# A change to a kernel

A Trainium2 kernel in raw Bass. Each change is traced through the code before it is run; then its result is given, and at the end why.

## The inputs

From the reference program:

~~~python
D_MODEL = 1024
BATCH = 1
SEQ = 512
DEPTH = 2
GRID_W = 64
CTX_LEN = 256
N_EVEN = (DEPTH + 1) // 2
N_ODD = DEPTH // 2
NORM_EPS = 1e-6
N_MOD = 6
SSD_WIDTH = D_MODEL
SSD_HEAD_DIM = 64
SSD_HEADS = SSD_WIDTH // SSD_HEAD_DIM
SSD_STATE = 128
SSD_GROUPS = 2
SSD_CONV = 3
SSD_CHUNK = 128
SSD_XBC = SSD_WIDTH + 2 * SSD_GROUPS * SSD_STATE
DT_PROJ_SCALE = 0.1
HY_WIDTH = D_MODEL
HY_SHORT = 3
HY_BANDS = 16
HY_EMB = 1 + 2 * HY_BANDS
HY_FFN = 64
HY_FAST_DECAY = 0.3
HY_SLOW_DECAY = 1.5
HY_DECAY_TARGET = 1e-2
COL_XBC = SSD_WIDTH
COL_DT = COL_XBC + SSD_XBC
COL_HY = COL_DT + 2 * SSD_HEADS
IN_COLS = COL_HY + 3 * HY_WIDTH
MIX_WIDTH = SSD_WIDTH + HY_WIDTH
ATTN_HEAD_DIM = 64
ATTN_Q_HEADS = 16
ATTN_KV_HEADS = 4
ATTN_GROUP = ATTN_Q_HEADS // ATTN_KV_HEADS
ATTN_Q_WIDTH = ATTN_Q_HEADS * ATTN_HEAD_DIM
ATTN_KV_WIDTH = ATTN_KV_HEADS * ATTN_HEAD_DIM
QKV_COLS = ATTN_Q_WIDTH + 2 * ATTN_KV_WIDTH
ATTN_SCALE = ATTN_HEAD_DIM ** -0.5
WINDOW = 128
ATTN_BLOCK = 128
~~~

The reference program's inputs, by name, type and shape:

~~~text
x: float32 [1, 512, 1024]
c: float32 [1, 1024]
ctx: float32 [1, 256, 1024]
c_ctx: float32 [1024]
ada_w: float32 [2, 1024, 6144]
ada_b: float32 [2, 6144]
norm1_g: float32 [2, 1024]
norm2_g: float32 [2, 1024]
hy_in_w: float32 [1, 1024, 5664]
ssd_conv_w: float32 [1, 3, 1536]
ssd_conv_b: float32 [1, 1536]
ssd_dt_bias: float32 [1, 2, 16]
ssd_a_log: float32 [1, 2, 16]
ssd_d: float32 [1, 16]
ssd_norm_g: float32 [1, 1024]
hy_conv_w: float32 [1, 3, 3072]
hy_conv_b: float32 [1, 3072]
hy_w1: float32 [1, 33, 64]
hy_b1: float32 [1, 64]
hy_w2: float32 [1, 64, 64]
hy_b2: float32 [1, 64]
hy_w3: float32 [1, 64, 64]
hy_b3: float32 [1, 64]
hy_w4: float32 [1, 64, 2048]
hy_freq: float32 [1, 3, 64]
hy_bias: float32 [1, 1024]
hy_out_w: float32 [1, 2048, 1024]
attn_qkv_w: float32 [1, 1024, 1536]
attn_sinks: float32 [1, 16]
attn_out_w: float32 [1, 1024, 1024]
ffn_w_in: float32 [2, 1024, 5632]
ffn_w_out: float32 [2, 2816, 1024]
final_g: float32 [1024]
~~~

## The kernel

This version passes the check below. Parts that the changes do not touch are left out, as marked.

~~~python
import concourse.bass as bass
import numpy as np
from concourse import mybir
from contextlib import ExitStack
D = 1024
LAT, CTX = 512, 256
TOK = LAT + CTX
P = 128
KT = D // P
HEADS, HD, GROUPS, STATE = 16, 64, 2, 128
XBC_BLKS = (D + 2 * GROUPS * STATE) // P
HY_FFN, HY_BANDS = 64, 16
# ... lines 13 to 62 left out
def plan():
    used, turn, out, last = [0, 0, 1], 0, [], None
    for kind, layer, _ in JOBS:
        n = job_blocks(kind)
        if n == 1 and kind != last:
# ... lines 68 to 75 left out
        last = kind
# ... lines 77 to 87 left out
def along(values, i):
    if isinstance(i, int):
# ... lines 90 to 93 left out
class Count:
# ... lines 95 to 104 left out
    def enter(self, i, per):
        self.i, self.per, self.base = i, per, self.n
        if not isinstance(i, int):
# ... lines 108 to 112 left out
def build_kernel(nc, A, out):
# ... lines 114 to 119 left out
    with ctx:
# ... lines 121 to 157 left out
        ACR = part("decay_rows", hn_at, 0, TOK)
        MASKS = part("masks", w_at, spare1 + 1024, 3, P)
        PICK = part("row_picks", w_at, spare1 + 1408, 32)
# ... lines 161 to 238 left out
        PS = ctx.enter_context(nc.psum_tensor("psum", [P, 8, 512], f32))
# ... lines 240 to 249 left out
        def dvec(name, base, i, step=1):
            at = i * step + (_cols[name] + base)
            return V[:, bass.ds(at, 1)] if not isinstance(at, int) else V[:, at:at + 1]
# ... lines 253 to 283 left out
        def at_row(ap, k):
            return ap[:, bass.ds(k, 1), :].rearrange("p a b -> p (a b)")
# ... lines 286 to 362 left out
        def _(pe):
            mm = pe.matmul
# ... lines 365 to 374 left out
            def tiles(gs, acc, b, n, rhs, segs, first, last, by_tile=None):
                s = gs[0] % SLOTS
                for k in range(n):
                    if by_tile:
                        by_tile[0](k)
                    st, en = first and k == 0, last and k == n - 1
                    high, low = rhs(k)
                    for lo, hi in segs:
                        mm(acc[:, lo:hi], WH[:, b, k, :], high[:, lo:hi], start=st, stop=False)
                        mm(acc[:, lo:hi], WL[:, s, HALF * b + k, :], high[:, lo:hi], start=False, stop=False)
                    if by_tile:
                        by_tile[1](k)
                    for lo, hi in segs:
                        ins = mm(acc[:, lo:hi], WH[:, b, k, :], low[:, lo:hi], start=False, stop=en)
# ... lines 389 to 403 left out
            def ada(gs, i):
                for part in range(2):
                    jobs = [g + part for g in gs]
                    s = jobs[0] % SLOTS
                    for b in range(2):
# ... lines 409 to 411 left out
                        for k in range(2):
                            rows = slice(64 * b + 32 * k, 64 * b + 32 * k + 32)
                            ins = mm(PS[rows, 6, :], CS[:, 4 * part + 2 * b + k, :],
# ... lines 415 to 417 left out
            def flips(gs, i):
# ... lines 419 to 422 left out
                for q in range(4):
                    col = along([4 * JOBS[g][2] + 2 * q + 96 * JOBS[g][1] for g in gs], i)
                    dst = PS[:, 7, bass.ds(col, 2)] if not isinstance(col, int) else PS[:, 7, col:col + 2]
                    ins = mm(dst, row[:, q * P:q * P + P], vec("sel", 0, 2), start=True, stop=True)
# ... lines 427 to 430 left out
            def norm_sums(segs=SEGS):
                for k in range(KT):
                    pe.wait_ge(sq_ready, k + 1)
                    for a, b in segs:
                        ins = mm(NP[:, a:b], C[:, ONES, :], T[:, k % 2, a:b], start=k == 0, stop=k == KT - 1)
                    ins.then_inc(sq_mm, 1)
            def norm_sum(n, segs=SEGS):
                tiles = segs[-1][1] // P
                pe.wait_ge(sums_ready, n + 1)
                for t in range(tiles):
                    ins = mm(NS[:, 2 * t:2 * t + 2], T[:, 3, t * P:t * P + P], C[:, ONES, 0:2],
# ... lines 442 to 444 left out
                for t in range(tiles):
                    ins = mm(NP[:, t * P:t * P + P], RS[1][:, 2 * t:2 * t + 1].broadcast_to([P, P]),
# ... lines 447 to 459 left out
            for layer in range(3):
                if layer:
                    pe.wait_ge(mlp_sin, layer)
                for a, b in SEGS:
                    if layer == 0:
                        ins = mm(PSF[0:64, a:b], W1S[0:HY_EMB, :], ZT[0:HY_EMB, a:b], start=True, stop=True)
                    else:
                        ins = mm(PSF[0:64, a:b], WS[0:64, layer - 1, :], HF[0:64, layer - 1, a:b],
# ... lines 468 to 472 left out
            for c in range(2):
                for t in range(6):
# ... lines 475 to 479 left out
                    for j in range(2):
                        ins = mm(PS[:, 2 * (n % 2) + j, :], HF[0:64, 2, t * P:t * P + P],
# ... lines 482 to 485 left out
                def filter_roots():
# ... lines 487 to 490 left out
                    for q in range(8):
                        ins = mm(PS[:, 4, 2 * q:2 * q + 2], SSA[:, q // 4, P * (q % 4):P * (q % 4) + P],
# ... lines 493 to 495 left out
                    for q in range(8):
                        ins = mm(PSF[0:1, 2048 + P * q:2048 + P * q + P], KR[:, 2 * q:2 * q + 1], C[:, IDENT, :],
# ... lines 498 to 501 left out
                for m in range(6):
# ... lines 503 to 510 left out
                    for odd in range(2):
                        ts = (2 * odd, 2 * odd + 1) if f < 2 else (4 + odd,)
                        for t in ts:
                            o = (t * 256 + f * P) if f < 2 else (1024 + (t - 4) * P)
                            ins = mm(PS[:, 2 * (n % 2) + odd, :], C3[:, j, o:o + P], SD[:, j, t, :],
# ... lines 516 to 536 left out
            def spectrum(c, f, j, bank):
                for odd in range(2):
                    ts = (2 * odd, 2 * odd + 1) if f < 2 else (4 + odd,)
                    for t in ts:
                        o = (t * 256 + f * P) if f < 2 else (1024 + (t - 4) * P)
                        ins = mm(PS[:, bank + odd, :], C4[:, j, o:o + P],
# ... lines 543 to 572 left out
            def inverse(j):
# ... lines 574 to 581 left out
                for lat in (True, False):
                    n = 256 if lat else P
                    for odd in range(2):
                        at = (0 if lat else LAT) + odd * n
                        fs = (0, 1) if lat else (4,)
                        for f in fs:
                            o = (f * 512 if lat else 1024) + odd * n
                            up = f + 2 if lat else 5
                            mm(TP[:, at:at + n], KS[:, odd, f, rows], C4[:, 0, o:o + n], start=f == fs[0], stop=False)
                            ins = mm(TP[:, at:at + n], KS[:, odd, up, rows], C4[:, 1, o:o + n], start=False,
# ... lines 592 to 602 left out
                two_blocks([g], 0, hn, between=middle)
                ada([g + 1], 0)
                if n:
                    inverse(2 * n - 1)
            for n in range(4):
                g = AT["z"] + 3 * n
                def middle():
                    if n == 0:
                        inverse(6)
                    flips([g - 2], 0)
                two_blocks([g], 0, hn, between=middle)
                if n == 0:
                    inverse(7)
                ada([g + 1], 0)
            pe.wait_ge(g_ready, 8)
            pe.wait_ge(wdt_lo, 1)
            for k in range(KT):
                for w, moved in ((WDH, HNH0), (WDL, HNH0), (WDH, HNL)):
                    for a, b in SEGS:
                        ins = mm(TP[0:32, a:b], w[:, k, :], moved[:, k, a:b],
                                 start=k == 0 and w is WDH and moved is HNH0, stop=k == KT - 1 and moved is HNL)
            ins.then_inc(dt_mm, 1)
            pe.wait_ge(dt_rows, 1)
            for t in range(6):
                ins = mm(PS[:, 4, 32 * t:32 * t + 32], T[0:32, 0, t * P:t * P + P], C[0:32, IDENT, 0:32],
                         start=True, stop=True)
            ins.then_inc(dt_tok, 1)
            def transposes_x(blk):
                if blk == 0:
                    pe.wait_ge(dta_raw, 1)
                else:
                    pe.wait_ge(xt_copied, blk)
                pe.wait_ge(xs_ready, blk + 1)
                for t in range(6):
                    ins = pe.transpose(TP[:, t * P:t * P + P], XBC[:, blk, t * P:t * P + P], C[:, IDENT, :])
                ins.then_inc(xt_mm, 1)
            for n in range(6):
                two_blocks([AT["xbc"] + n], 0, hn, between=(lambda: flips([AT["xbc"] - 2], 0)) if n == 0 else
                           None if n == 5 else (lambda: transposes_x(2 * n - 2)))
                if n == 5:
                    pe.wait_ge(nac_ready, 1)
                    pe.wait_ge(mods_b, 1)
                    for t in range(6):
                        for q in range(2):
                            ins = mm(NP[32 * q:32 * q + 32, t * P:t * P + P], NAC[:, 32 * t:32 * t + 32], C[:, IDENT, :],
                                     start=True, stop=True)
                    ins.then_inc(rows_at, 1)
                    transposes_x(8)
                if n:
                    transposes_x(2 * n - 1)
                if n == 2:
                    pe.wait_ge(dt_a, 1)
                    for d in range(2):
                        mm(PS[:, 6, 192 * 0 + 96 * d:96 * d + 96].rearrange("p (t h) -> p t h", t=6),
                           C[:, KGTJ if d == 0 else KLTJ, :], DTA[:, :, 16 * d:16 * d + 16], start=True, stop=True)
                    mm(PS[:, 6, 192:384], C[:, ONES, :], DTS[:, 192:384], start=True, stop=True)
                    for d in range(2):
                        ins = mm(PS[:, 7, 272:464].rearrange("p (t h) -> p t h", t=6)[:, :, 16 * d:16 * d + 16],
                                 C[:, LE if d == 0 else GE, :], DTA[:, :, 16 * d:16 * d + 16], start=True, stop=True)
                    ins.then_inc(dec_mm, 1)
            pe.wait_ge(xs_ready, 12)
            pe.wait_ge(dec_ready, 1)
            pe.wait_ge(mods_b, 1)
            pe.wait_ge(xt_copied, 10)
            for u in range(2):
                pe.wait_ge(pair_free[u], uses(u, AT["out0"]))
            def at_least(sem_, value):
                if not (isinstance(value, int) and value <= 0):
                    pe.wait_ge(sem_, value)
            def products_cb(s, d, t):
                pe.wait_ge(s_bst, s + 1)
                at_least(s_cbm, s)
                for g in range(2):
                    ins = mm(PS[:, 5, g * P:g * P + P], BST[d][:, g, :],
                             XBC[:, 10 + g, bass.ds(t * P, P)], start=True, stop=True)
                ins.then_inc(s_cb, 1)
            def segs(s, d, t, b):
                at_least(s_exp, s * 4 + (b - 1))
                r = b % 2
                mm(PS[:, r, :].rearrange("p (h c) -> p h c", h=4), MASKS[:, 0, :],
# ... lines 683 to 690 stand in the diff
                for h in range(HEADS):
                    k, e = divmod(h, 2)
                    c = 16 * d + h
                    ins = mm(PS[64 * e:64 * e + 64, 2 + k // 4, P * (k % 4):P * (k % 4) + P],
                             PICK[0:64, c:c + 1].bitcast(f32).broadcast_to([64, 64]),
                             ACR[0:64, bass.ds(t * P, P)].bitcast(f32), start=True, stop=True)
                ins.then_inc(s_e, 1)
            def carried(s, d, t, half):
                at_least(s_yadd, s * 2 + (half - 1))
                at_least(s_stf, s * 2 + (half - 3))
                for k in range(4):
                    ins = mm(PS[:, 6 + half, k * P:k * P + P], HST[:, d, 512 * half + P * k:512 * half + P * k + P],
                             XBC[:, 10 + half, bass.ds(t * P, P)], start=True, stop=True)
                ins.then_inc(s_z, 1)
            def heads(s, d, b):
                if b == 0:
                    pe.wait_ge(s_xdt, s + 1)
                if b in (0, 2):
                    pe.wait_ge(s_ze, s * 2 + (b // 2 + 1))
                pe.wait_ge(s_mc, s * 4 + (b + 1))
                r = b % 2
                for h in range(4 * b, 4 * b + 4):
                    hh = h - 4 * b
                    acc = PSF[64 * (h % 2):64 * (h % 2) + 64, 3072 + P * (h // 2):3072 + P * (h // 2) + P]
                    ins = mm(acc, XDT[d][:, 64 * h:64 * h + 64], LB[:, r, hh * P:hh * P + P], start=True, stop=True)
                ins.then_inc(s_y, 1)
            def states(s, d, g):
                if g == 0:
                    pe.wait_ge(s_xde, s + 1)
                at_least(s_stf, s * 2 + g)
                mm(PS[:, 4, :], BST[d][:, 2 + g, :], XDE[:, 512 * g:512 * g + 512], start=True, stop=True) \
                    .then_inc(s_st, 1)
            def turn(s0, chunks, last):
                for d in range(2):
                    s = s0 + d
                    t, after = chunks[d + 1], chunks[d + 2]
                    more = not (last and d == 1)
                    before = (not (isinstance(s, int) and s == 0)) and not (last and d == 1)
                    heads(s, d, 0)
                    segs(s, d, t, 2)
                    carried(s, d, t, 1)
                    heads(s, d, 1)
                    if before:
                        states(s - 1, 1 - d, 1)
                    segs(s, d, t, 3)
                    if more:
                        products_cb(s + 1, 1 - d, after)
                    heads(s, d, 2)
                    if more:
                        spread_decay(s + 1, 1 - d, after)
                        segs(s + 1, 1 - d, after, 0)
                        carried(s + 1, 1 - d, after, 0)
                    heads(s, d, 3)
                    if more:
                        segs(s + 1, 1 - d, after, 1)
                    if not last:
                        states(s, d, 0)
            pe.wait_ge(rows_split, 1)
            spread_decay(0, 0, 4)
            segs(0, 0, 4, 0)
            products_cb(0, 0, 4)
            segs(0, 0, 4, 1)
            pe.wait_ge(st_zero, 1)
            carried(0, 0, 4, 0)
            chunk_turns(pe, turn, True)
            mixed = lambda k: ((YGH[:, 1, k, :], YGL[1][:, k, :]) if k < KT else
                               (YGH[:, 0, k - KT, :], YGL[0][:, k - KT, :]))
            mixed_waits = waits(mix_hi, 0, mix_lo, 0)
            half_ready([G0], 0, 0)
            first = pair(pair_ready([G0], 0, 0))
            tiles([G0], first, 0, KT, mixed, SEGS, True, False, mixed_waits)
            norm_sums()
            half_ready([G0], 0, 1)
            tiles([G0], first, 1, KT, lambda k: mixed(KT + k), SEGS, False, True,
                  [lambda k, wait=wait: wait(KT + k) for wait in mixed_waits])
            def res_block(name, rhs, segs=SEGS, by_tile=None, skip=0):
                def body(gs, i, r):
                    if isinstance(r, int) and r < skip:
                        return
                    one_block(gs, i, rhs, segs, by_tile if len(gs) == 1 and isinstance(r, int) and r == 0 else None)
# ... lines 771 to 773 left out
            def feed_forward(layer, n, segs):
                norm_sum(n, segs)
                for half in range(2):
                    name = f"{layer}{half}"
                    def up(gs, i, r):
                        ready = half == 0 and isinstance(r, int) and r == 0
# ... lines 780 to 788 left out
            def rotated(b, n):
# ... lines 790 to 792 left out
                mm(PS[:, 6, :], C[:, ROT, :], T[:, b, 0:LAT], start=True, stop=True).then_inc(q_rot, 1)
# ... lines 794 to 799 left out
            for t in range(6):
                acc = PSF[:, 2048 + 256 * t:2048 + 256 * t + 256] if t < 4 else PS[:, 7, 256 * (t - 4):256 * (t - 3)]
                for k in range(KT):
# ... lines 803 to 805 left out
                    mm(acc, h, wh, start=k == 0, stop=False)
                    prev = mm(acc, h, wl, start=False, stop=False)
                    ins = mm(acc, l, wh, start=False, stop=k == KT - 1)
# ... lines 809 to 816 left out
            def score_pair(p):
# ... lines 818 to 820 left out
                for c, (at0, at1, key) in enumerate(cuts):
                    for e in range(2):
# ... lines 823 to 825 left out
                        ins = mm(PSF[:, 1024 * e + at0:1024 * e + at1], QT[rows, 2 * g + j, b * P:b * P + P],
# ... lines 827 to 838 left out
            def values(item, part):
# ... lines 840 to 846 left out
                for t in range(0, 2) if part == 0 else range(2, nt):
                    kt = lo + t if t < nl else 4 + t - nl
                    for e in range(2):
                        heads_e = PT[item % 2].rearrange("p (j e) c -> p j e c", e=2)[:, :, e, t * P:t * P + P]
                        ins = mm(PS[64 * e:64 * e + 64, 6, 0:256].rearrange("p (j c) -> p j c", j=2),
# ... lines 852 to 854 left out
            def spread_sums(item):
# ... lines 856 to 858 left out
                for h in range(4):
                    j, e = divmod(h, 2)
                    ins = mm(PS[64 * e:64 * e + 64, 7, j * P:j * P + P],
                             REC[:, 4 * item + h:4 * item + h + 1].broadcast_to([P, 64]), C[:, IDENT, :],
# ... lines 863 to 886 left out
        def _(act):
# ... lines 888 to 901 left out
            act.dma_start(BB[:, :], A["hy_bias"][0:1, 0:512].broadcast_to([P, 512])).then_inc(bias_in, 16)
# ... lines 903 to 1059 left out
            def place_b(s, d, t):
                if not (isinstance(s, int) and s < 2):
                    act.wait_ge(s_st, s * 2 - 2)
                    apart()
                run(BST[d][:, 0:2, :], XBC[:, 8:10, bass.ds(t * P, P)], ACT.Copy)
                run(BST[d][:, 2:4, :], BT[:, bass.ds(t, 1), :, :].rearrange("p a b c -> p (a b) c"),
                    ACT.Copy).then_inc(s_bst, 1)
            def keep_cb(s, d):
                act.wait_ge(s_cb, s + 1)
                if not (isinstance(s, int) and s < 2):
                    act.wait_ge(s_mc, s * 4 - 4)
                run(CBM[:, d, :, :], PS[:, 5, 0:256].rearrange("p (g c) -> p g c", g=2), ACT.Copy).then_inc(s_cbm, 1)
            def spread_exp(s):
                act.wait_ge(s_e, s + 1)
                if not (isinstance(s, int) and s == 0):
                    act.wait_ge(s_zadd, s * 2)
                run(EB, PSF[:, 1024:2048], ACT.Exp).then_inc(s_eexp, 1)
            def turn(s0, chunks, last):
                for d in range(2):
                    s, t = s0 + d, chunks[d + 1]
                    for b in range(4):
                        if b == 3 and not (last and d == 1):
                            place_b(s + 1, 1 - d, chunks[d + 2])
                        act.wait_ge(s_seg, s * 4 + (b + 1))
                        if not (isinstance(s, int) and s == 0 and b < 2):
                            act.wait_ge(s_y, s * 4 + (b - 1))
                        r = b % 2
                        for h in range(4):
                            ins = run(LB[:, r, h * P:h * P + P], PS[:, r, h * P:h * P + P], ACT.Exp,
                                      bias=NAC[:, bass.ds(t * 32 + (16 * d + 4 * b + h), 1)])
                        ins.then_inc(s_exp, 1)
                    if not (last and d == 1):
# ... lines 1092 to 1191 left out
        def _(dve):
# ... lines 1193 to 1209 left out
            def mods(layer, lo, hi):
                ab = V[:, _cols["ada_b"] + 48 * layer + lo:_cols["ada_b"] + 48 * layer + hi]
                return TT(MOD[:, layer, lo:hi, :], MODP[:, layer, lo:hi, :],
                          ab.unsqueeze(2).broadcast_to([P, hi - lo, 2]), ALU.add)
            def gains(which, layer, m, name):
                g = vec(name, 8 * layer, 8).unsqueeze(2).broadcast_to([P, KT, 2])
# ... lines 1216 to 1263 left out
            def norm(n, which=None, layer=0, shift=0, segs=SEGS, last=False):
# ... lines 1265 to 1269 left out
                for k in range(KT):
                    if last:
# ... lines 1272 to 1316 left out
            def spectrum_products(n, v):
# ... lines 1318 to 1323 left out
                both = lambda x: x.unsqueeze(1).broadcast_to([P, 2, 512])
                k0, k1 = KS[:, :, low_f, cols], KS[:, :, up, cols]
                TT(N4[:, 0:2, :], both(v[0]), k0, ALU.mult)
                TT(N4[:, 3, :], v[2], KS[:, 0, up, cols], ALU.mult)
                ch.link(TT(N4[:, 2, :], v[2], KS[:, 1, up, cols], ALU.mult))
                TT(k0, both(v[1]), k0, ALU.mult)
                TT(k1, both(v[3]), k1, ALU.mult).then_inc(u_prod, 1)
            for n in range(8):
                gs = [AT["uv"] + 3 * n]
                for b in range(2):
                    conv(gs, 0, b, "hcw", 24, lambda nm, o: dvec(nm, o + 8 + 8 * b, n), 2 * n + b + 1)
                    next_high(gs, 0, b)
                if 4 <= n < 7:
                    for j in range(2):
                        spectrum_sums(2 * n - 8 + j, US[0], 4)
                    spectrum_products(n - 4, US[0])
            def x0_conv(n, b):
                g = AT["x0"] + 3 * n
                conv([g], 0, b, "hcw", 24, lambda nm, o: dvec(nm, o, 2 * n + b), 16 + 2 * n + b + 1, G[:, 2 * n + b, :])
                next_high([g], 0, b)
            def gate(j):
                dve.wait_ge(inv_mm, j + 1)
                for seg, (lo, hi) in enumerate(SEGS):
                    turned = TP[:, lo:hi].rearrange("p (two m) -> p two m", two=2)
                    g = G[:, j, lo:hi].rearrange("p (m two) -> p two m", two=2)
                    q = 4 * seg + j % 4
                    ins = STT(g, turned, INVL[j // 4][:, q:q + 1], g, ALU.mult, ALU.mult)
                ins.then_inc(g_ready, 1)
            dve.wait_ge(tp_mm, 8)
            for m in range(2):
                spectrum_sums(6 + m, US[1], 2 * (m % 3))
            for m in range(2, 4):
                spectrum_sums(6 + m, US[0], 2 * (m % 3))
            spectrum_products(3, US[1])
            dve.wait_ge(u_prod, 4)
            for m in range(4, 6):
                spectrum_sums(6 + m, US[1], 2 * (m % 3))
            spectrum_products(4, US[0])
            x0_conv(0, 0)
            spectrum_products(5, US[1])
            x0_conv(0, 1)
            for n in range(1, 4):
                x0_conv(n, 0)
                gate(2 * n - 2)
                x0_conv(n, 1)
                gate(2 * n - 1)
            for n in range(4):
                for b in range(2):
                    next_high([AT["z"] + 3 * n], 0, b)
                    if n == 0:
                        gate(6 + b)
            dve.wait_ge(dt_tok, 1)
            raw, e, q = SPT, SPU[:, 1, :], SPU[:, 0, :]
            ch.link(TT(raw.rearrange("p (t h) -> p t h", t=6), PS[:, 4, 0:192].rearrange("p (t h) -> p t h", t=6),
                       vec("dtb", 0, 32).unsqueeze(1).broadcast_to([P, 6, 32]), ALU.add))
            STT(q, raw, -1.0, raw, ALU.mult, ALU.max).then_inc(dta_raw, 1)
            dve.wait_ge(sp_exp, 2)
            s2, r = DTS[:, 0:192], DTS[:, 192:384]
            ch.link(TS(r, e, 2.0, None, ALU.add))
            ch.link(dve.reciprocal(r, r))
            ch.link(TT(e, e, r, ALU.mult))
            ch.link(TT(s2, e, e, ALU.mult))
            ch.link(TS(q, s2, 1.0 / 17, None, ALU.mult))
            for m in range(7, 0, -1):
                ch.link(STT(q, q, 1.0 / (2 * m + 1), s2, ALU.add, ALU.mult))
            ch.link(STT(q, q, 1.0, e, ALU.add, ALU.mult))
            ch.link(TS(raw, raw, 0.0, None, ALU.max))
            ch.link(STT(DTS[:, 0:192], q, 2.0, raw, ALU.mult, ALU.add))
            STT(DTA[:, :, :], DTP[:, :, :], -1.0, vec("alog", 0, 32).unsqueeze(1).broadcast_to([P, 6, 32]),
                ALU.mult, ALU.mult).then_inc(dt_a, 1)
            dve.wait_ge(flipped, 24)
            mods(0, 16, 48)
            mods(1, 16, 48).then_inc(mods_b, 1)
            dve.wait_ge(mods_b, 1)
            gains(1, 0, 4, "n2").then_inc(pair_free[2], 1)
            gains(2, 1, 1, "n1")
            gains(3, 1, 4, "n2").then_inc(gains_ready, 1)
            for n in range(6):
                for b in range(2):
                    if n < 5:
                        next_high([AT["xbc"] + n], 0, b)
                    conv([AT["xbc"] + n], 0, b, "scw", 12, lambda nm, o: dvec(nm, o, 2 * n + b), 24 + 2 * n + b + 1)
# ... lines 1406 to 1411 stand in the diff
            dve.wait_ge(rows_at, 1)
            ch.link(dve.tensor_copy(ACR[0:64, :], NP[0:64, :]))
            TT(ACR[32:64, :], NP[32:64, :], ACR[32:64, :].bitcast(f32), ALU.subtract).then_inc(rows_split, 1)
            dve.wait_ge(st_zero, 1)
            dve.wait_ge(dec_ready, 1)
            dve.wait_ge(xt_copied, 10)
            dve.wait_ge(dx_ready, KT)
            def at(ap3, t):
                return ap3[:, bass.ds(t, 1), :].rearrange("p a b -> p (a b)")
            def weigh(s, d, b):
                g, r = b // 2, b % 2
                if b == 0:
                    dve.wait_ge(s_cbm, s + 1)
                dve.wait_ge(s_exp, s * 4 + (b + 1))
                l3 = LB[:, r, :].rearrange("p (h c) -> p h c", h=4)
                TT(l3, l3, CBM[:, d, g, :].unsqueeze(1).broadcast_to([P, 4, P]), ALU.mult).then_inc(s_mc, 1)
            def decay_carried(s, half):
                dve.wait_ge(s_eexp, s + 1)
                dve.wait_ge(s_z, s * 2 + (half + 1))
                e = EB[:, 512 * half:512 * half + 512]
                TT(e, e, PS[:, 6 + half, :], ALU.mult).then_inc(s_ze, 1)
            def add_y(s, t, half):
                dve.wait_ge(s_zadd, s * 2 + (half + 1))
                dve.wait_ge(s_y, s * 4 + (2 * half + 2))
                xs = XBC[:, 4 * half:4 * half + 4, bass.ds(t * P, P)]
                TT(xs, xs, PS[:, 6 + half, :].rearrange("p (k c) -> p k c", k=4), ALU.add).then_inc(s_yadd, 1)
            def add_state(s, d, g):
                if g == 0:
                    dve.wait_ge(s_decay, s + 1)
                dve.wait_ge(s_st, s * 2 + (g + 1))
                hg = HST[:, d, 512 * g:512 * g + 512]
                TT(hg, hg, PS[:, 4, :], ALU.add).then_inc(s_stf, 1)
            def turn(s0, chunks, last):
                for d in range(2):
                    s, told, t = s0 + d, chunks[d], chunks[d + 1]
                    before = not (isinstance(s, int) and s == 0)
                    weigh(s, d, 0)
                    if before:
                        add_y(s - 1, told, 1)
                        if not (last and d == 1):
                            add_state(s - 1, 1 - d, 0)
                    weigh(s, d, 1)
                    decay_carried(s, 1)
                    weigh(s, d, 2)
                    if before and not (last and d == 1):
                        add_state(s - 1, 1 - d, 1)
                    if before:
                        dve.wait_ge(s_yadd, s * 2)
                    add_y(s, t, 0)
                    weigh(s, d, 3)
                    if not (last and d == 1):
                        decay_carried(s + 1, 0)
            decay_carried(0, 0)
            chunk_turns(dve, turn)
            add_y(STEPS - 1, 0, 1)
            dve.wait_ge(s_yadd, 2 * STEPS)
            dve.wait_ge(s_bst, STEPS)
            for b in range(2):
                split_high([G0], 0, b)
            for k in range(KT):
                TT(XBC[:, k, :], XBC[:, k, :], Z[:, k, :], ALU.mult).then_inc(yz_ready, 1)
            dve.wait_ge(n_sqrt, 2)
            ch.link(dve.reciprocal(T[:, 3, :], T[:, 2, :]))
            for k in range(KT):
                STT(XBC[:, k, :], XBC[:, k, :], vec("sng", k), T[:, 3, :], ALU.mult, ALU.mult).then_inc(n_mul, 1)
            def column(layer, m, k, j):
                c = k * 1 + 8 * m if not isinstance(k, int) else k + 8 * m
                return MOD[:, layer, bass.ds(c, 1), j:j + 1].rearrange("p a b -> p (a b)")
            def res(name, layer, m, segs, squares=True):
                two = name == "out1"
                lo, hi = segs[0][0], segs[-1][1]
                if squares:
                    ch.link(dve.memset(T[:, 3, lo:hi], 0.0))
                def body(gs, i, r):
                    if not two:
                        next_high(gs, i, 0)
                    for b in range(2 if two else 1):
                        if two or b == 0:
                            next_high(gs, i, b if two else 1)
                        k = r if not two else 2 * r + b
# ... lines 1492 to 1600 left out
            norm(5, segs=(SEGS[0],), last=True)
        @block.gpsimd
        def _(pool):
# ... lines 1604 to 1624 left out
            pool.dma_start(BB[:, :], A["hy_bias"][0:1, 512:1024].broadcast_to([P, 512])).then_inc(bias2_in, 16)
# ... lines 1626 to 1653 left out
            pool.wait_ge(wdt_hi, 1)
            TT(WDL[:, :, :], WD[:, :, :], WDH[:, :, :].bitcast(f32), ALU.subtract).then_inc(wdt_lo, 1)
            low([AT["uv"]], 0)
            low_parts(0, high=HNH0)
            def product(n):
                low([AT["uv"] + 3 * (n + 1)], 0, (0,))
                for b in range(2):
                    read([AT["uv"] + 3 * n], 0, b, pool)
                if n:
                    pool.wait_ge(tp_mm, n)
                TT(T[:, 2, :], T[:, 0, :], T[:, 1, :], ALU.mult).then_inc(u_ready, 1)
                low([AT["uv"] + 3 * (n + 1)], 0, (1,))
            def spectrum_parts(n, first):
                c, f = divmod(n, 3)
                low_f, up = (f, f + 2) if f < 2 else (4, 5)
                cols = slice(512 * c, 512 * c + 512)
                if first:
                    pool.wait_ge(u_prod, n + 1)
                    TT(N4[:, 0, :], N4[:, 0, :], KS[:, 1, low_f, cols], ALU.subtract)
                    TT(N4[:, 1, :], N4[:, 1, :], KS[:, 0, low_f, cols], ALU.add)
                    TT(N4[:, 3, :], N4[:, 3, :], KS[:, 1, up, cols], ALU.subtract)
                    TT(N4[:, 2, :], N4[:, 2, :], KS[:, 0, up, cols], ALU.add).then_inc(p_half, 1)
                else:
                    pool.wait_ge(p_half, n + 1)
                    for odd, op in ((0, ALU.add), (1, ALU.subtract)):
                        for at, k in enumerate((low_f, up)):
                            ins = TT(KS[:, odd, k, cols], N4[:, at, :], N4[:, 2 + at, :], op)
                    ins.then_inc(p_ready, 1)
            for n in range(8):
                if n >= 5:
                    spectrum_parts(n - 5, True)
                    spectrum_parts(n - 5, False)
                product(n)
            x0 = AT["x0"]
            spectrum_parts(3, True)
            spectrum_parts(3, False)
            low(following([x0]), 0, (0,))
            spectrum_parts(4, True)
            spectrum_parts(4, False)
            low(following([x0]), 0, (1,))
            spectrum_parts(5, True)
            low(following([x0 + 3]), 0, (0,))
            spectrum_parts(5, False)
            low(following([x0 + 3]), 0, (1,))
            for n in range(2, 4):
                low(following([x0 + 3 * n]), 0)
            loops(pool, 4, lambda i: low(following([AT["z"] + 3 * n for n in range(4)]), i))
            for n in range(5):
                low([AT["xbc"] + n + 1], 0)
            pool.wait_ge(xs_ready, XBC_BLKS)
            pool.memset(HST[:, :, :], 0.0).then_inc(st_zero, 1)
            pool.wait_ge(dec_ready, 1)
            def at(ap3, t):
                return ap3[:, bass.ds(t, 1), :].rearrange("p a b -> p (a b)")
            TOT = DEC[:, 192:384].rearrange("p (t h) -> p t h", t=6)
            XTF = region(6144, 6, D)
            def add_carried(s, t, half):
                pool.wait_ge(s_ze, s * 2 + (half + 1))
                xs = XBC[:, 4 * half:4 * half + 4, bass.ds(t * P, P)]
                TT(xs, xs, EB[:, 512 * half:512 * half + 512].rearrange("p (k c) -> p k c", k=4), ALU.add) \
                    .then_inc(s_zadd, 1)
            def scale_x(s, d, t):
                if not (isinstance(s, int) and s < 2):
                    pool.wait_ge(s_y, s * 4 - 4)
                    pool.wait_ge(s_xde, s - 1)
                TT(XDT[d].rearrange("p (h c) -> p h c", h=HEADS), at(XTF, t).rearrange("p (h c) -> p h c", h=HEADS),
                   at(DTP, t)[:, 16 * d:16 * d + 16].unsqueeze(2).broadcast_to([P, HEADS, HD]), ALU.mult) \
                    .then_inc(s_xdt, 1)
            def decay_state(s, d, t):
                pool.wait_ge(s_z, s * 2 + 2)
                h3 = HST[:, d, :].rearrange("p (h c) -> p h c", h=HEADS)
                TT(h3, h3, at(TOT, t)[:, 16 * d:16 * d + 16].unsqueeze(2).broadcast_to([P, HEADS, HD]),
                   ALU.mult).then_inc(s_decay, 1)
            def to_end(s, d, t):
                pool.wait_ge(s_xdt, s + 1)
                if not (isinstance(s, int) and s == 0):
                    pool.wait_ge(s_st, s * 2)
                dec = DEC[:, 96 * d:96 * d + 96].rearrange("p (t h) -> p t h", t=6)
                TT(XDE.rearrange("p (h c) -> p h c", h=HEADS), XDT[d].rearrange("p (h c) -> p h c", h=HEADS),
                   dec[:, bass.ds(t, 1), :].rearrange("p a b -> p (a b)").unsqueeze(2)
# ... lines 1734 to 1747 stand in the diff
            pool.wait_ge(dx_ready, KT)
            scale_x(0, 0, 4)
            add_carried(0, 4, 0)
            chunk_turns(pool, turn)
            low([G0], 0)
            for n in range(2 * KT):
                j, k = (1, n) if n < KT else (0, n - KT)
                src = (G if j else XBC)[:, k, :]
                pool.wait_ge(mix_hi, n + 1)
                TT(YGL[j][:, k, :], src, YGH[:, j, k, :].bitcast(f32), ALU.subtract).then_inc(mix_lo, 1)
            next_low("out0", 8, 2)
            def out_low(item):
                g, b = divmod(item, 4)
                pool.wait_ge(at_othi, item + 1)
                rows = slice(b * P, b * P + P)
                TT(OTL[:, 2 * g:2 * g + 2, rows], OF.rearrange("p (j c) -> p j c", j=2),
                   OTH[:, 2 * g:2 * g + 2, rows].bitcast(f32), ALU.subtract).then_inc(at_otlo, 1)
            def feed_forward(layer, n, segs):
                low_parts(n, segs)
                for half in range(2):
                    next_low(f"up{layer}{half}", FH, 1)
                    if layer == 1 and half == 1:
                        for r in range(7):
                            low([AT["down11"] + r + 1], 0)
                    else:
                        next_low(f"down{layer}{half}", 8)
            feed_forward(0, 1, SEGS)
            low_parts(2)
            pool.wait_ge(blocks_done, 2 * AT["qkv"])
            pool.dma_start(RC[:, :, :], A["rope"].rearrange("p (a b) -> p a b", a=2)).then_inc(rope_in, 16)
            pool.dma_start(MASK, A["amask"]).then_inc(mask_in, 16)
            for r in range(6):
                low([AT["qkv"] + r + 1], 0)
            pool.wait_ge(at_nsink, 1)
            for g in range(KV):
                if g:
                    pool.wait_ge(at_exp, 16 * g)
                pool.tensor_copy(MS[:, :, 0], NSINK[:, 4 * g:4 * g + 4]).then_inc(at_sink, 1)
                for item in range(max(4 * g - 2, 0), 4 * g + 2):
                    out_low(item)
            out_low(14)
            out_low(15)
            for r in range(4):
                low([AT["out1"] + r + 1], 0)
            feed_forward(1, 3, (SEGS[0],))
def _constants():
    k = np.arange(P)
    K, J = k[:, None], k[None, :]
    c = np.zeros((P, 7, P), np.float32)
    c[:, IDENT] = K == J
    c[:, ONES] = 1
    c[:, KGTJ] = K > J
    c[:, KLTJ] = K < J
    c[:, LE] = K <= J
    c[:, GE] = K >= J
    for m in range(P):
        c[m + 16 if m % 32 < 16 else m - 16, ROT, m] = -1 if m % 32 < 16 else 1
    left, right, none = np.where(J >= K, 0, FAR), np.where(J <= K, 0, FAR), np.zeros((P, P))
    amask = np.concatenate([left, none, right, none, none, left, none, none, none], 1).astype(np.float32)
    def in_turn(v):
        return np.concatenate([v[0::2], v[1::2]])
    def table(shift, turned=False):
        parts = []
        for fn in (np.cos, np.sin):
            cols = []
            for L in (LAT, CTX):
                t, f = in_turn(np.arange(L)) + shift, np.arange(L // 2) + 0.5
                m = fn(np.pi * (f[:, None] * t[None, :] if turned else t[:, None] * f[None, :]) / L)
                cols.append(m.reshape(-1, P, m.shape[1]).transpose(1, 0, 2).reshape(P, -1))
            parts.append(np.concatenate(cols, 1))
        return np.concatenate(parts, 1).astype(np.float32)
    f4 = np.float32
    feats, wins = [], []
    for L in (LAT, CTX):
        t = np.arange(L, dtype=f4)
        unit = t / f4(L - 1)
        ang = f4(2.0 * np.pi) * t / f4(L)
        f = np.linspace(1e-4, HY_BANDS - 1, HY_BANDS, dtype=f4)
        feats.append(in_turn(np.concatenate([unit[:, None], np.cos(ang[:, None] * f), -np.sin(ang[:, None] * f)], 1)).T)
        deltas = np.linspace(np.log(1e-2) / 1.5, np.log(1e-2) / 0.3, D, dtype=f4)
# ... lines 1828 to 1922 left out
~~~

## The check

Each version is built for the chip and then run in the instruction-level simulator with its race detector on. The run must end, and the outputs must be finite and agree with the reference within bounds. A version can fail by a data race, a semaphore race, a deadlock, NaN or inf, wrong values, a read of memory that it has not written, or a refusal by the build. The simulator fills memory that was never written with NaN and refuses most reads of bytes that still belong to an earlier tile. The race detector takes semaphore waits and drains, with what follows from them, as order. Queue order serves between TensorE's matmuls and transposes, except in the row-tile case below; on another engine it does not order a compute instruction's write after an earlier compute instruction's read, whatever the distance. It also counts as data races, when nothing orders them, two engines on one PSUM bank and 32-partition quadrant, reads included; two matmuls from different row tiles of one tiling mode into one bank and quadrant; and two Pool instructions in which different Q7 cores both read or both write the same 16 partitions, the cores being counted from each operand's start partition. A wait on an engine's compute instruction covers its earlier compute instructions. Most reads of SBUF or PSUM bytes last written under another tensor's name are refused, padding included.

## Change 1, to the kernel above

~~~diff
--- before.py
+++ after.py
@@ -683,8 +683,8 @@
                    MASKS[:, 1 + d, :].unsqueeze(1).broadcast_to([P, 4, P]), start=True, stop=False)
                 for h in range(4):
                     c = 16 * d + 4 * b + h
-                    ins = mm(PS[:, r, h * P:h * P + P], PICK[0:64, c:c + 1].broadcast_to([64, P]),
-                             ACR[0:64, bass.ds(t * P, P)], start=False, stop=h == 3)
+                    ins = mm(PS[:, r, h * P:h * P + P], PICK[:, c:c + 1].broadcast_to([P, P]),
+                             ACR[:, bass.ds(t * P, P)], start=False, stop=h == 3)
                 ins.then_inc(s_seg, 1)
             def spread_decay(s, d, t):
                 at_least(s_eexp, s)
@@ -1406,6 +1406,8 @@
             dve.wait_ge(blocks_done, 2 * G0)
             TS(MASKS[:, 0, :], C[:, IDENT, :], -FAR, None, ALU.mult)
             dve.tensor_copy(MASKS[:, 1:3, :], C[:, KGTJ:KLTJ + 1, :])
+            dve.memset(PICK[64:128, :], 0.0)
+            dve.memset(ACR[64:128, :], 0.0)
             for q in range(2):
                 rows = slice(32 * q, 32 * q + 32)
                 TS(PICK[rows, :], C[rows, IDENT, 32 * q:32 * q + 32], -1.0, None, ALU.mult)
@@ -1734,14 +1736,13 @@
                    .broadcast_to([P, HEADS, HD]), ALU.mult).then_inc(s_xde, 1)
             def turn(s0, chunks, last):
                 for d in range(2):
-                    s, told = s0 + d, chunks[d]
-                    if not (isinstance(s, int) and s == 0) and not (last and d == 1):
-                        decay_state(s - 1, 1 - d, told)
+                    s, t = s0 + d, chunks[d + 1]
                     if not (last and d == 1):
                         scale_x(s + 1, 1 - d, chunks[d + 2])
-                    add_carried(s, chunks[d + 1], 1)
                     if not last:
-                        to_end(s, d, chunks[d + 1])
+                        decay_state(s, d, t)
+                        to_end(s, d, t)
+                    add_carried(s, t, 1)
                     if not (last and d == 1):
                         add_carried(s + 1, chunks[d + 2], 0)
             pool.wait_ge(xt_copied, 10)
~~~

### Trace

1. The diff, in order.
 - Hunk 1 (PE `segs`): the four accumulating matmuls take `PICK[:, c:c + 1].broadcast_to([P, P])` and `ACR[:, ...]`, so K goes from 64 to 128. Output is still PSUM bank `r = b % 2`; flags and `s_seg` are unchanged.
 - Hunk 2 (DVE): two memsets zero `PICK[64:128, :]` and `ACR[64:128, :]`, after the wait on `blocks_done` and before the `PICK` row writes.
 - Hunk 3 (Pool `turn`): the order becomes scale_x(s+1), decay_state(s), to_end(s), add_carried(s,1), add_carried(s+1,0). It was decay_state(s-1), scale_x(s+1), add_carried(s,1), to_end(s), add_carried(s+1,0). It touches `HST`, `XDT`, `XDE`, `XBC`, `s_decay`, `s_xdt`, `s_xde` and `s_zadd`.

2. Hunk 1, values. Do rows 64 to 127 add anything? The sum gains PICK[64:128] times ACR[64:128], both zero after hunk 2, so the added terms are 0·0. Rows 0 to 63 are formed as before: `PICK[rows, :]` for q = 0, 1 covers 0:32 and 32:64, and `ACR[0:64, :]` comes from `NP[0:64, :]`. Without the memsets, rows 64 to 127 would be unwritten or another tensor's bytes. With them every read byte was last written under its own name, provided `part` gives both tensors 128 partitions. `MASKS` comes from the same helper with shape `3, P` and is used as `MASKS[:, 0, :]` at 128 rows, so the helper gives 128 partitions.

3. Hunk 1, columns and groups. `c = 16 * d + 4 * b + h` reaches 16+12+3 = 31, inside PICK's 32 columns. `bass.ds(t * P, P)` with t = 5 ends at 768 = TOK. The output is [128, 128] in one bank. The opening matmul with `start=True` already spans K = 128 and the whole 512 columns; the next four add to it. Now all five use the full row range, so no new row tile enters banks 0 and 1. `spread_decay` keeps K = 64 in row tile 0 and goes to banks 2 and 3, where both column halves share that row tile. No row-tile conflict arises.

4. Hunk 2, order before. Is someone still reading these bytes? ACR sits at `hn_at, 0`, over the normalised input of the projections. The last matmul readers are the xbc blocks, and `dve.wait_ge(blocks_done, 2 * G0)` stands directly above. The `WDH`/`HNH0` matmuls precede the xbc blocks on PE, so waiting for the later PE work covers them. Pool's `low_parts(0, high=HNH0)` precedes the matmuls that use its result. PICK[64:128] has the same column bytes as PICK[0:64], written at this same point. The left-out `part` offsets cannot be added up, but neither tensor grows.

5. Hunk 2, order after. Does PE see the zeros? The DVE queue runs the memsets, the PICK writes, `dve.wait_ge(rows_at, 1)`, the copy into ACR[0:64] and then the TT that increments `rows_split`. PE issues `pe.wait_ge(rows_split, 1)` before `spread_decay(0, 0, 4)` and `segs(0, 0, 4, 0)`. A wait on an engine's compute instruction covers its earlier compute instructions, so both memsets are covered. The memset rows (64:128) and the later copy rows (0:64) are disjoint, so the DVE neighbours do not conflict.

6. Hunk 2, legality. The memsets start at partition 64, write SBUF and have one output each. `.bitcast(f32)` on PICK and ACR suggests a float32r type of 4 bytes. Zero is exact in it. The Trainium skill does not say anything against a VectorE memset of that type, and the helper bodies are left out, so a little doubt remains here without a finding.

7. Hunk 3, counts. STEPS is 12: two directions over the six chunks. The old decay ran for s-1 with s = 1..10, that is 0..9. The new one is under `if not last`, with s = 0..9. Both make 10 increments. DVE `add_state(s - 1, ...)` waits `s_decay >= s` for s up to 10, needing 10. The chunk was `told = chunks[d]` for step s-1 and is now `chunks[d + 1]` for step s, the same chunk; direction 1-d of s-1 equals d of s. to_end keeps s = 0..9. The counts agree.

8. Hunk 3, HST races. decay_state(s) writes HST[:, d] after `s_z >= 2s+2`, so both carried(s,0) and carried(s,1) have read it. Could it overtake add_state(s-2, d, 1)? That one makes s_stf = 2s-2. PE's carried(s,1) first waits `s_stf >= 2s + (1-3) = 2s-2`, so s_z = 2s+2 implies it. For s = 5: s_z 12, s_stf 8, from add_state(3,1). For s = 0 and 1 the previous write is Pool's memset; `st_zero` is waited by PE before carried(0,0), and s_z carries that back. Afterwards add_state(s,0) waits `s_decay >= s+1`. Add_state(s-1), which may run beside decay_state(s), touches the other direction's slice. Ordered.

9. Hunk 3, XDT and XDE. scale_x(s+1) overwrites XDT[1-d]: it waits `s_y >= 4s` (heads of s-1) and `s_xde >= s` (to_end(s-1)), both finished in the preceding turn. At s+1 = 1 the buffer is fresh. to_end(s) waits `s_xdt >= s+1` and `s_st >= 2s`, so states(s-1,1) has read XDE. All operands start at partition 0 across 128, so the Q7 cores line up.

10. Hunk 3, is there a cycle? Take s = 0: decay_state needs s_z 2, from carried(0,1), whose bounds are 0 and -2; before it heads(0,0) needs scale_x(0) and s_ze 1, both done without this turn. to_end(0) skips s_st. add_carried(0,1) needs s_ze 2. It proceeds.
 Take s = 5: decay needs carried(5,1), which needs s_yadd 10 from add_y(4,1), which needs s_zadd 10 from add_carried(4,1), issued in the prior turn. to_end(5) now precedes add_carried(5,1) and needs s_st 10 from states(4,1), after heads(5,1). heads(5,1) needs s_mc 22. DVE reaches weigh(5,1) after add_y(4,1) and add_state(4,0), which need s_zadd 10, s_decay 5 and s_st 9; all come from earlier turns. states(4,1) needs s_stf 9, that add_state(4,0). None needs add_carried(5,1), which gives s_zadd 12.
 The users of 12 are add_y(5,1) and spread_exp(6), both later. At s = 10 and 11 Pool does no decay or to_end, and scale_x(11) needs s_xde 10, given by to_end(9). No cycle.

11. Hunk 3, XBC and EB. Add_carried(s,1) may follow add_y(s-1,1) on the same chunk. It waits `s_ze >= 2s+2`, whose DVE instruction comes after that add_y in the queue. spread_exp(s+1) still waits s_zadd 2s+2 before EB is rewritten. The order of increments on s_zadd (half 1 of s, half 0 of s+1) is kept, so each wait meets a single increment.

12. Weighing. No fault was found. The riskiest new access is decay_state(s) running a step earlier on HST, closed by `at_least(s_stf, s * 2 + (half - 3))` ahead of the increment of s_z. The next is the 128-row read of ACR, closed by the memsets and `rows_split`. What remains is the unseen memory plan and the builder's view of the memset type. The forecast is that the version passes.

Verdict before the run: it passes the check (chance of passing: 80 in 100).

### Result

The version was refused by the build.

~~~text
AssertionError: memset: ap has dtype dt.float32r, which MEMSET cannot write (the compiler back end fails NEFF generation with NCC_IXCG864, an ISA check); memset a float32 bitcast of the access pattern instead, ap.bitcast(dt.float32), which fills it with the constant's float32 bits (a float32r matmul truncates the low 12 mantissa bits of whatever the tile holds)
  line 1920, in kernel: build_kernel(nc, args, out)
  line 1191, in build_kernel: @block.vector
  line 1409, in _: dve.memset(PICK[64:128, :], 0.0)
~~~

## Trying a fix

The message says that MEMSET cannot write a float32r access pattern, and line 1409 names `dve.memset(PICK[64:128, :], 0.0)`. Hunk 2 added that line. PICK is therefore float32r, and the builder stopped at the first of the two memsets. ACR is likely float32r too: it feeds the same matmuls and its other uses take `.bitcast(f32)`, so the next line would be refused in turn. Step 6 suspected the type but recorded no finding. The fault is the dtype under which zeros are written, before any event order matters. A repair can write the same zero bytes through a float32 view. Bitcasting both destinations keeps the 128-row matmuls and needs no zero tile. Zero stays exact when the low mantissa bits are cut.

~~~diff
--- before.py
+++ after.py
@@ -1407,6 +1407,6 @@
             TS(MASKS[:, 0, :], C[:, IDENT, :], -FAR, None, ALU.mult)
             dve.tensor_copy(MASKS[:, 1:3, :], C[:, KGTJ:KLTJ + 1, :])
-            dve.memset(PICK[64:128, :], 0.0)
-            dve.memset(ACR[64:128, :], 0.0)
+            dve.memset(PICK[64:128, :].bitcast(f32), 0.0)
+            dve.memset(ACR[64:128, :].bitcast(f32), 0.0)
             for q in range(2):
                 rows = slice(32 * q, 32 * q + 32)
~~~

Both memsets now write float32 views of the same tensors, so the builder should accept them and rows 64 to 127 hold zeros before `rows_split`. Extents, counts and space are unchanged. The remaining risk was hidden by the refusal: ACR's upper rows may overlap a tensor still in use under the left-out memory plan, or the reordered Pool turn may race. The printed waits close the Pool accesses, so a pass is likely. Chance of passing: 84 in 100.

The patched version passed the check.

The pass confirms that both bitcast memsets build and that the wider matmuls and the Pool order pass together; no hunk was tested alone, and the patched version was not run on a chip. The patch cures the fault and gives up nothing. The cause says of ACR that "its other uses take `.bitcast(f32)`": the copy into `ACR[0:64, :]`, the output of the `TT` and the read in `segs` do not. ACR's own dtype was inferred, as its helper is left out.

## Why change 1 failed

The rule comes from the build's message: a MEMSET may not have a float32r output, whatever constant it writes, while a float32 view of the same bytes is allowed. Before the change the printed lines filled PICK through `TS(PICK[rows, :], ...)` and ACR through `dve.tensor_copy(ACR[0:64, :], NP[0:64, :])` and a `TT`. None of these is a MEMSET, so the rule did not apply to them.

On a chip. The build refuses this version, so no program exists and nothing reaches a chip.

The trace in hindsight. The forecast went wrong at step 6. It inferred from `.bitcast(f32)` that PICK and ACR are "a float32r type of 4 bytes", then let the memsets stand because "Zero is exact in it". Exactness of the value was checked; whether MEMSET may have that output dtype was assumed.

The printed code gave a warning. `PICK[0:64, c:c + 1].bitcast(f32)` and `ACR[32:64, :].bitcast(f32)` suggest that neither tensor is plain float32. The printed memsets that stood before the change, on `HST` and `T`, have targets that no printed line bitcasts. The new lines were therefore the only printed memsets on tensors that the code bitcasts to f32, and step 12 kept "the builder's view of the memset type" as a remaining doubt while forecasting a pass.

The counts in steps 7 to 11 hold on recounting, and the patched version, which keeps the same Pool order and wider matmuls, agrees with them.

To carry over. When a change adds a memset, check its output dtype against what MEMSET can write: float32r is refused, and the float32 bitcast of the same access pattern is accepted. Where the declaration is not in view, other lines that read the tensor through `.bitcast(f32)` are a sign that it may be float32r.
